# A change to a kernel

A Trainium2 kernel in raw Bass. Each change is traced through the code before it is run; then its result is given, and at the end why.

## The inputs

From the reference program:

~~~python
D_MODEL = 1024
BATCH = 1
SEQ = 256
DEPTH = 1
DEC_BATCH = 8
DEC_SEQ = 8
PAST_LEN = 2048
PAGE_SIZE = 128
N_META = 16
HEAD_DIM = 64
A_WIDTH = D_MODEL // 2
A_HEADS = A_WIDTH // HEAD_DIM
B_WIDTH = D_MODEL // 2
B_HEADS = B_WIDTH // HEAD_DIM
W_LORA = 64
A_LORA = 64
G_LORA = 128
A_PROJ = 3 * A_WIDTH + W_LORA + A_LORA + G_LORA
B_PROJ = 3 * B_WIDTH + B_HEADS
P_TOTAL = A_PROJ + B_PROJ + 2 * D_MODEL
N_GROUPS = 4
EXP_PER_GROUP = 8
N_EXPERTS = N_GROUPS * EXP_PER_GROUP
TOP_K_IN_GROUP = 2
EXPERT_FF = D_MODEL // 4
Q_BLOCK = 128
RMS_EPS = 1e-6
GN_EPS = 64e-5
NEG_INF = -1e30
kernel_name = 'rwkv7_fox_gated_hier_moe_step'
~~~

The reference program's inputs, by name, type and shape:

~~~text
x_prompt: float32 [1, 256, 1024]
x_sample: float32 [8, 8, 1024]
cache_k: float32 [1, 160, 128, 8, 64]
cache_v: float32 [1, 160, 128, 8, 64]
cache_logf: float32 [1, 160, 128, 8]
state_rwkv: float32 [1, 8, 8, 64, 64]
state_shift: float32 [1, 8, 1792]
page_table: int32 [8, 16]
meta_tokens: float32 [16, 1024]
ln1_w: float32 [1, 1024]
w_in: float32 [1, 1024, 5384]
rwkv_mu: float32 [1, 1792]
rwkv_w0: float32 [1, 512]
rwkv_w2: float32 [1, 64, 512]
rwkv_a0: float32 [1, 512]
rwkv_a2: float32 [1, 64, 512]
rwkv_g2: float32 [1, 128, 512]
rwkv_k_k: float32 [1, 512]
rwkv_k_a: float32 [1, 512]
rwkv_r_k: float32 [1, 8, 64]
rwkv_lnx_w: float32 [1, 512]
rwkv_lnx_b: float32 [1, 512]
fox_q_norm: float32 [1, 64]
fox_k_norm: float32 [1, 64]
fox_f_bias: float32 [1, 8]
proj_a: float32 [1, 512, 1024]
proj_b: float32 [1, 512, 1024]
w_out: float32 [1, 1024, 1024]
ln2_w: float32 [1, 1024]
router_grp: float32 [1, 1024, 4]
router_exp: float32 [1, 1024, 32]
exp_w1: float32 [1, 32, 1024, 256]
exp_w3: float32 [1, 32, 1024, 256]
exp_w2: float32 [1, 32, 256, 1024]
ln_f: float32 [1024]
~~~

## The kernel

This version passes the check below. Parts that the changes do not touch are left out, as marked.

~~~python
import itertools
import math
import concourse.bass as bass
from concourse import mybir
from contextlib import ExitStack
DM, SEQ, NMETA, HD = 1024, 256, 16, 64
DB, DS = 8, 8
PAGE, NPAGES = 128, 16
AW = BW = DM // 2
NH = AW // HD
NPAIR = NH // 2
LORA, GL = 64, 128
AP_ = 3 * AW + 2 * LORA + GL
NG, EPG, FF = 4, 8, 256
NE = NG * EPG
LP = NMETA + SEQ
NS = DB * DS
T = LP + NS
P = 128
KT = DM // P
# ... lines 21 to 26 stand in the diff
LAST = LP % CH
NCH = LP // CH + 1
DECAY = math.exp(-0.5)
RMS_EPS, GN_EPS, NEG = 1e-6, 64e-5, -1e30
SLOTS, SLOT = 8, 2048
CAP = 32
# ... lines 33 to 38 stand in the diff
class Chain:
    def __init__(self, eng, sem):
        self.eng, self.sem, self.n, self.at = eng, sem, 0, 0
    def __call__(self, ins):
        ins.then_inc(self.sem, 1)
        self.n += 1
        self.eng.wait_ge(self.sem, self.at + self.n)
# ... lines 46 to 48 left out
class Space:
    def __init__(self, tensor, lo, hi):
        self.t, self.at, self.hi = tensor, lo, hi
    def __call__(self, *shape, parts=P):
        n = math.prod(shape)
        assert self.at + n <= self.hi, (self.at, n, self.hi)
        v = self.t[0:parts, self.at:self.at + n]
        self.at += n
        if len(shape) > 1:
            names = [f"d{i}" for i in range(len(shape))]
            v = v.rearrange(f"p ({' '.join(names)}) -> p {' '.join(names)}",
                            **{a: s for a, s in zip(names[1:], shape[1:])})
        return v
def bc(ap, axis, n):
    shape = list(ap.shape)
    return ap.unsqueeze(axis).broadcast_to(shape[:axis] + [n] + shape[axis:])
def build(nc, A, O):
    f32, i32 = mybir.dt.float32, mybir.dt.int32
    ALU, ACT, AX = mybir.AluOpType, mybir.ActivationFunctionType, mybir.AxisListType
    add, sub, mult, vmax, vmin = ALU.add, ALU.subtract, ALU.mult, ALU.max, ALU.min
    ctx = ExitStack()
    sems = {}
    def S(name):
        if name not in sems:
            sems[name] = nc.alloc_semaphore(name=name)
        return sems[name]
# ... lines 75 to 78 left out
    with ctx:
        NF = 53024
        arena = ctx.enter_context(nc.sbuf_tensor("arena", [P, NF], f32))
        pt_row = ctx.enter_context(nc.sbuf_tensor("pt_row", [1, DB * NPAGES], i32))
        pt_col = ctx.enter_context(nc.sbuf_tensor("pt_col", [P, 1], i32))
        bank = [ctx.enter_context(nc.psum_tensor(f"bank{i}", [P, 512], f32)) for i in range(8)]
# ... lines 85 to 87 left out
        ident = keep(P)
        ones = keep(P)
        headones = keep(P)
        tri_tok = keep(P)
# ... lines 92 to 98 left out
        xnT = keep(KT, T)
# ... lines 100 to 103 left out
        base = keep.at
# ... lines 105 to 108 left out
        ln_row = A["ln_rows"]
# ... lines 110 to 133 left out
        ss, ms, rt, rstd = (small[:, i * NT:(i + 1) * NT] for i in range(4))
# ... lines 135 to 154 left out
        def page_load(eng, tile, n, src, page, sem):
            eng.dma_start(tile[n:P:4, :], src[bass.ds(page, 1)].rearrange("a (p j) n -> (a p) (j n)", j=4))\
                .then_inc(sem, 16)
        def load_pages(sp, s, pages):
# ... lines 159 to 168 stand in the diff
            n, a = divmod(j, 2)
            if a == 0 and ks[0] == 0:
# ... lines 171 to 177 stand in the diff
            n = QUAD * q + QE * part + j
            return n if n < FIRST else (n - FIRST) % QUAD
        def expert_load(sp, q, part, j):
            s = load_slot(q, part, j)
            sp.dma_start(wslot[s], A["w_exp"][QE * q + j, part]).then_inc(full[s], 16)
# ... lines 183 to 185 left out
        with nc.Block("proj") as block:
            @block.sync
            def _(sp):
                sp.dma_start(xt[0:NMETA, 0, :], A["meta"]).then_inc(S("x_in0"), 16)
                sp.dma_start(xt[NMETA:P, 0, :], A["xp"][0:P - NMETA, :]).then_inc(S("x_in0"), 16)
                sp.dma_start(xt[:, 1, :], A["xp"][P - NMETA:2 * P - NMETA, :]).then_inc(S("x_in1"), 16)
                sp.dma_start(xt[0:NMETA, 2, :], A["xp"][2 * P - NMETA:SEQ, :]).then_inc(S("x_in2"), 16)
                sp.dma_start(xt[NMETA:ROWS[2], 2, :], A["xs"]).then_inc(S("x_in2"), 16)
                sp.dma_start(lnb, ln_row[0, :].partition_broadcast(P)).then_inc(S("ln_in"), 16)
# ... lines 195 to 209 left out
            def _(pool):
                ch = Chain(pool, S("pool_self"))
                def mask(ap, pattern, op, fill, basev, cmul):
                    ch(nc.gpsimd.affine_select(out=ap, in_=ap, compare_op=op, fill=fill, base=basev,
                                               pattern=pattern, channel_multiplier=cmul))
# ... lines 215 to 643 left out
        with nc.Block("rwkv_pre") as block:
# ... lines 645 to 721 left out
            def _(act):
                def gate_out(j):
# ... lines 724 to 730 stand in the diff
# ... lines 731 to 866 left out
        with nc.Block("rwkv_pairs") as block:
# ... lines 868 to 1120 left out
            def _(act):
                cp = lambda out, in_, **k: nc.scalar.activation(out, in_, ACT.Copy, **k)
                b3 = lambda b: bank[b][:, 0:NT * P].rearrange("p (j t) -> p j t", j=NT)
                for g in range(NPAIR):
                    act.wait_ge(S("w_alT"), g + 1)
                    cp(al_tm[:, g], b3(0), scale=-1.0).then_inc(S("w_al_sb"), 1)
                    act.wait_ge(S("w_vT"), g + 1)
                    cp(v_tm[:, g], b3(1)).then_inc(S("w_v_sb"), 1)
                    act.wait_ge(S("w_beT"), g + 1)
                    cp(be_tm[:, g], b3(6)).then_inc(S("w_bk_sb"), 1)
                    act.wait_ge(S("w_bkT"), g + 1)
                    cp(ke_tm[:, g], b3(7)).then_inc(S("w_bk_sb"), 1)
                qv = lambda g: qb[:, g].rearrange("p h j a c -> p (h j) a c")[:, :, 1, :]
                for g in range(NPAIR):
                    act.wait_ge(S("w_t_sb"), g + 1)
                    cp(qv(g), bank[2 * g][:, 0:192].rearrange("p (a c) -> p a c", c=CH)).then_inc(S("w_q_sb"), 1)
# ... lines 1137 to 1139 left out
                    cp(bvn[:, g], b3(2 * g + 1)).then_inc(S("w_bv_sb"), 1)
                def gate_out(j, b):
                    n = j - GT_PRE
# ... lines 1143 to 1149 stand in the diff
                        cp(qv(g), bank[2 * g + 1][:, 0:384].rearrange("p (a s c) -> p a s c", s=2, c=CH)[:, :, 1, :])\
# ... lines 1151 to 1154 left out
                for g in range(NPAIR):
                    act.wait_ge(S("w_s0T"), g + 1)
                    cp(s0c[:, g].rearrange("p b v -> p (b v)"), bank[2 * g][:, :]).then_inc(S("w_s0_sb"), 1)
                wv = wt.rearrange("p g j (i c) -> p (g j) i c", i=4)
                act.wait_ge(S("w_wt"), 1)
                for i in (2, 3):
                    cp(wv[:, :, i, :], bank[i][:, 0:384].rearrange("p (a c) -> p a c", c=CH)).then_inc(S("w_wt_sb"), 1)
                for g in range(NPAIR):
                    act.wait_ge(S("w_x"), g + 1)
                    cp(um[:, g], b3(4 + g)).then_inc(S("w_x_sb"), 1)
                for g in range(NPAIR + 1):
                    if g < NPAIR:
                        act.wait_ge(S("w_os"), g + 1)
                        cp(ar[:, AL, g, LP:T], bank[5][:, 0:NS]).then_inc(S("w_os_sb"), 1)
# ... lines 1169 to 1181 left out
            def _(dve):
                ch = Chain(dve, S("w_dve"))
                TT, STT = nc.vector.tensor_tensor, nc.vector.scalar_tensor_tensor
# ... lines 1185 to 1267 left out
        free_k = free_o + NPAIR * TW - (TW - T)
# ... lines 1269 to 1271 left out
        mark_k1 = sp5.at
# ... lines 1273 to 1281 left out
        after = low(P)
# ... lines 1283 to 1290 left out
        mx, nm, sums, rs = (early(n) for n in (5, 1, 5, 2))
# ... lines 1292 to 1299 left out
        with nc.Block("rwkv_post") as block:
# ... lines 1301 to 1386 left out
            def _(act):
                def gate_out(j):
                    n = j - GT_PAIRS
# ... lines 1390 to 1396 stand in the diff
                gate_out(GT_PAIRS)
# ... lines 1398 to 1448 left out
        valid = ident.rearrange("p (g c) -> p g c", g=NPAIR)[:, :, 0:2 * DS]
        vpool = [S(f"v_full{m}") for m in range(4)]
        vneed = lambda b, m: (vpool[m], 64 * b) if b else (full[4 + m], first_fill[4 + m] + 64)
# ... lines 1452 to 1458 stand in the diff
            def _(sp):
# ... lines 1460 to 1467 left out
                sp.dma_start(gsb, gates_dram.rearrange("j p t -> p j t")).then_inc(gates_in, 16)
# ... lines 1469 to 1585 left out
            def _(dve):
# ... lines 1587 to 1592 left out
                def turn_bias(b):
                    src = bass.AP(rsuf.tensor, rsuf.offset + b * NPAGES * NH, [rsuf.ap[0], [NH, NPAGES], [1, 32]])
# ... lines 1595 to 1645 left out
                scale_out(DB - 1)
# ... lines 1647 to 1672 stand in the diff
        sp7 = Space(arena, free_o - NPAIR * T, free_k)
        ohg, w4, eg = (sp7(NT, NG) for _ in range(3))
        el = sp7(NT, NG, EPG)
# ... lines 1676 to 1682 left out
        ss, ms, rt, rstd = (small[:, i * NT:(i + 1) * NT] for i in range(4))
        rt_x = small[:, 4 * NT:4 * NT + 1]
        jk = x2
        np_i = ctx.enter_context(nc.sbuf_tensor("np_i", [1, 1], i32))
        gop_i = ctx.enter_context(nc.sbuf_tensor("gop_i", [1, MAXOV], i32))
# ... lines 1688 to 1698 stand in the diff
                for j in range(QE):
# ... lines 1700 to 1706 left out
                for j in range(QE):
# ... lines 1708 to 1714 stand in the diff
                for d in range(ND):
                    b0 = 2 * (d % 4)
# ... lines 1717 to 1720 left out
                        pe.wait_ge(S("tg_sb"), 2 * (d - 4) + 2)
# ... lines 1722 to 1732 stand in the diff
                            if k % 2 == 0:
                                pe.wait_ge(full[n], mfills[n])
# ... lines 1735 to 1766 stand in the diff
                turn_x2(0)
                out_proj(2, range(KT // 2))
# ... lines 1769 to 1785 stand in the diff
            def _(act):
                act.wait_ge(gates_in, 16)
                for d in range(ND):
                    nc.scalar.activation(gsb[:, 2 * d:2 * d + 2, :], gsb[:, 2 * d:2 * d + 2, :], ACT.Sigmoid)\
# ... lines 1790 to 1805 stand in the diff
                nc.scalar.activation(e12, e12, ACT.Exp).then_inc(S("e12_out"), 1)
            @block.gpsimd
            def _(pool):
# ... lines 1809 to 1816 left out
# ... lines 1817 to 1826 stand in the diff
                for d in range(ND):
                    b0 = 2 * (d % 4)
                    if d >= 2:
                        dve.wait_ge(S("m_ready"), d - 1)
# ... lines 1831 to 1837 stand in the diff
                                   nc.vector.tensor_reduce)
# ... lines 1839 to 1880 stand in the diff
# ... lines 1881 to 1884 left out
                dve.wait_ge(S("rconst"), 1)
                def first(x, m, d, w, oh):
# ... lines 1887 to 1889 left out
                    ch(TT(oh, w, bc(wm, 2, x.shape[2]), eq))
                g4 = lg[:, :, 0:NG]
                ch(TR(gm, g4, AX.X, vmax))
# ... lines 1893 to 1899 stand in the diff
                first(sel, m1, desc, w8, oh1)
                ch(STT(out=sel2, in0=oh1, scalar=NEG, in1=sel, op0=mult, op1=add))
# ... lines 1902 to 1922 left out
                ch(STT(out=posm, in0=bank[7][:, 0:NT * NE].rearrange("p (i g e) -> p i g e", i=NT, g=NG), scalar=1.0,
                       in1=pick, op0=add, op1=mult))
# ... lines 1925 to 1931 stand in the diff
        xg = sp9(2, KT, P)
        gT = sp9(NT, P)
        sig, hid = sp9(FF), sp9(FF)
        hT = sp9(2, P)
        yg = sp9(DM)
# ... lines 1937 to 1946 left out
        def freed(q, part, j):
            n = order.index((q, part, j))
            pq, pp_, _ = [order[m] for m in range(n) if load_slot(*order[m]) == load_slot(q, part, j)][-1]
# ... lines 1950 to 1956 stand in the diff
                for q, part, j in order[FIRST:]:
                    sp.wait_ge(*freed(q, part, j))
                    expert_load(sp, q, part, j)
                    if (q, part, j) == (OVQ, 2, QE - 1):
# ... lines 1961 to 1963 left out
                        with sp.Fori(0, n_pass) as p:
                            e = sp.value_load(gop_i[0:1, bass.ds(p, 1)], min_val=0, max_val=NE - 1)
                            sp.wait_ge(S("o_free"), p + 1)
                            for part in range(3):
# ... lines 1968 to 1992 stand in the diff
                        pe.wait_ge(S("xg_sb"), 2 * q)
                    gather(xg[:, q % 2], gsel[:, q], "xg_ps")
# ... lines 1995 to 2010 left out
# ... lines 2011 to 2023 stand in the diff
# ... lines 2024 to 2041 left out
# ... lines 2042 to 2048 stand in the diff
                def overflow(p):
# ... lines 2050 to 2068 left out
                    for half in range(2):
                        for f in range(2):
                            mm = nc.tensor.matmul(bank[4 + half][:, :], hT[:, f, :],
                                                  ow[2][:, f * DM + half * 512:f * DM + (half + 1) * 512],
                                                  start=(f == 0), stop=(f == 1))
# ... lines 2074 to 2084 stand in the diff
                for q in range(NQD):
                    hidden(q, 0)
                    if q:
                        scatter(q - 1)
# ... lines 2089 to 2095 stand in the diff
                            overflow(p)
                    if q < NQD - 1:
# ... lines 2098 to 2103 stand in the diff
                    for half in range(2):
                        act.wait_ge(S(wait), v + half + 1)
                        nc.scalar.activation(dst(half), bank[src + half][:, :], ACT.Copy).then_inc(S(done), 1)
# ... lines 2107 to 2124 left out
                for q in range(NQD):
                    act.wait_ge(S(used[1]), q + 1)
                    if q:
                        act.wait_ge(S("hid_ready"), q)
# ... lines 2129 to 2135 stand in the diff
                            overflow(p)
                    if q < NQD - 1:
# ... lines 2138 to 2140 left out
                        act.wait_ge(S("y_ps"), 2 * q)
# ... lines 2142 to 2157 stand in the diff
            def _(dve):
# ... lines 2159 to 2166 left out
                def weigh(q):
# ... lines 2168 to 2172 left out
                    ch(nc.vector.tensor_tensor(vw, v, bc(flat(wexp, e4), 3, CAP), mult))
# ... lines 2174 to 2186 stand in the diff
                    ch(TS(novf, tot, float(CAP), None, ALU.is_gt))
# ... lines 2188 to 2218 left out
                def overflow(p):
# ... lines 2220 to 2231 stand in the diff
                select(1)
                overflow_table()
                for q in range(NQD):
# ... lines 2235 to 2242 left out
                    ch(nc.vector.tensor_tensor(hid, bank[2][:, 0:FF], sig, mult))
# ... lines 2244 to 2269 stand in the diff
                accumulate(NQD - 1, (2,))
# ... lines 2271 to 2274 left out
def kernel(**inputs):
# ... lines 2276 to 2317 left out
    A, O, maps = {}, {}, {}
# ... lines 2319 to 2321 left out
        A[n] = nc.dram_tensor("in_" + n, a.shape, _mybir.dt.from_np(a.dtype), kind="ExternalInput").ap()
    for n, s in outs.items():
        O[n] = nc.dram_tensor("out_" + n, s, _mybir.dt.float32, kind="ExternalOutput").ap()
    A["cn_dram"] = nc.dram_tensor("cn_dram", (NS, NH), _mybir.dt.float32, kind="Internal").ap()
# ... lines 2326 to 2334 left out
~~~

## The check

Each version is built for the chip and then run in the instruction-level simulator with its race detector on. The run must end, and the outputs must be finite and agree with the reference within bounds. A version can fail by a data race, a semaphore race, a deadlock, NaN or inf, wrong values, a read of memory that it has not written, or a refusal by the build. The simulator fills memory that was never written with NaN and refuses most reads of bytes that still belong to an earlier tile. The race detector takes semaphore waits and drains, with what follows from them, as order. Queue order serves between TensorE's matmuls and transposes, except in the row-tile case below; on another engine it does not order a compute instruction's write after an earlier compute instruction's read, whatever the distance. It also counts as data races, when nothing orders them, two engines on one PSUM bank and 32-partition quadrant, reads included; two matmuls from different row tiles of one tiling mode into one bank and quadrant; and two Pool instructions in which different Q7 cores both read or both write the same 16 partitions, the cores being counted from each operand's start partition. A wait on an engine's compute instruction covers its earlier compute instructions. Most reads of SBUF or PSUM bytes last written under another tensor's name are refused, padding included.

## Change 1, to the kernel above

~~~diff
--- before.py
+++ after.py
@@ -21,6 +21,9 @@
 ROWS = [P, P, T - 2 * P]
 NT = len(ROWS)
 ATILES = AP_ // P
+TM = T - NMETA
+TROWS = [P, P, TM - 2 * P]
+HALF = DM // 2
 ZC = 1 + LP + DB * (1 + DS)
 TW = NT * P
 CH = 32
@@ -33,6 +36,7 @@
 QE = P // CAP
 NQD = NE // QE
 MAXOV = 2 * (T - NMETA) // (CAP + 1)
+assert TROWS[2] == P // 2 and NS == TROWS[2]
 MU, W0, A0, KK, KA, RK, LNW, LNB = (0, ATILES, ATILES + 4, ATILES + 8, ATILES + 12, ATILES + 16,
                                     ATILES + 20, ATILES + 24)
 NPRM = ATILES + 28
@@ -159,10 +163,10 @@
             src = A["ck"] if s < 4 else A["cv"]
             for n in range(4):
                 page_load(sp, slot[s], n, src, pages[n], full[s])
-        gates_dram = nc.dram_tensor("gates_dram", (2 * (DM // P), P, T), f32, kind="Internal").ap()
+        gates_dram = nc.dram_tensor("gates_dram", (2 * (DM // P), P, TM), f32, kind="Internal").ap()
         NGT = 2 * (DM // P)
         GT_PRE, GT_LEVELS, GT_SAMPLES, GT_PAIRS = 6, 10, 12, 14
-        stage = [arena[:, NF - (2 - i) * T:NF - (1 - i) * T] for i in range(2)]
+        stage = [arena[:, NF - (2 - i) * T:NF - (2 - i) * T + TM] for i in range(2)]
         def merge_load(n):
             return A["w_proj"][n] if n < 4 else A["w_out"][n - 4]
         def gate_mm(pe, j, b, ks):
@@ -171,7 +175,7 @@
                 pe.wait_ge(full[n], first_fill[n])
             w = slot[n].rearrange("p (k a n) -> p k a n", k=KT, a=2)
             for k in ks:
-                mm = nc.tensor.matmul(bank[b][:, 0:T], w[:, k, a, :], xnT[:, k, :], start=(k == 0), stop=(k == KT - 1))
+                mm = nc.tensor.matmul(bank[b][:, 0:TM], w[:, k, a, :], xnT[:, k, NMETA:T], start=(k == 0), stop=(k == KT - 1))
             return mm
         QUAD, FIRST = 3 * QE, len(wslot)
         def load_slot(q, part, j):
@@ -724,7 +728,7 @@
                     act.wait_ge(S("gt_ps"), j + 1)
                     if j >= 2:
                         act.wait_ge(S(f"gt_out{j % 2}"), 16 * (j // 2))
-                    nc.scalar.activation(stage[j % 2], bank[6 + j % 2][:, 0:T], ACT.Copy).then_inc(S("gt_sb"), 1)
+                    nc.scalar.activation(stage[j % 2], bank[6 + j % 2][:, 0:TM], ACT.Copy).then_inc(S("gt_sb"), 1)
                 act.wait_ge(S("z12_ready"), 2)
                 nc.scalar.activation(thw[0:LORA, :], z12[0:LORA, :], ACT.Tanh).then_inc(S("th_ready"), 1)
                 nc.scalar.activation(sgl, z13, ACT.Sigmoid).then_inc(S("sgl_ready"), 1)
@@ -1143,7 +1147,7 @@
                     act.wait_ge(S("w_gt"), n + 1)
                     if n >= 2:
                         act.wait_ge(S(f"w_gt_out{j % 2}"), 16 * (n // 2))
-                    cp(stage[j % 2], bank[b][:, 0:T]).then_inc(S("w_gt_sb"), 1)
+                    cp(stage[j % 2], bank[b][:, 0:TM]).then_inc(S("w_gt_sb"), 1)
                 for n in (2, 3):
                     for g in range(NPAIR):
                         act.wait_ge(S("w_t_sb"), NPAIR * (n - 1) + g + 1)
@@ -1390,7 +1394,7 @@
                     act.wait_ge(S("p_gt"), n + 1)
                     if n >= 2:
                         act.wait_ge(S(f"p_gt_out{j % 2}"), 16 * (n // 2))
-                    nc.scalar.activation(stage[j % 2], bank[6 + j % 2][:, 0:T], ACT.Copy).then_inc(S("p_gt_sb"), 1)
+                    nc.scalar.activation(stage[j % 2], bank[6 + j % 2][:, 0:TM], ACT.Copy).then_inc(S("p_gt_sb"), 1)
                 for g in range(NPAIR):
                     act.wait_ge(S("oc_ready"), g + 1)
                     nc.scalar.activation(osq[:, g, :], oo[:, g, :], ACT.Square).then_inc(S("osq_ready"), 1)
@@ -1452,7 +1456,7 @@
         cache_fills = [kneed(DB - 1, m) for m in range(4)] + [first_fill[4 + m] + 64 for m in range(4)]
         def page_part(s, n):
             return s[:, n * BW:(n + 1) * BW]
-        gsb = Space(arena, free_k, mark_k1)(NGT, T)
+        gsb = Space(arena, free_k, mark_k1)(NGT, TM)
         gates_in = nc.alloc_semaphore(name="gates_in")
         with nc.Block("cache") as block:
             @block.sync
@@ -1647,26 +1651,36 @@
                 keep_out(DB - 1)
         retire()
         sp6 = Space(arena, free_o - NPAIR * T, free_k)
-        mT = sp6(KT, T)
+        mT = sp6(KT, TM)
         sp6 = Space(arena, free_k, tail - SLOT)
-        h2 = sp6(NT, DM)
+        NHT = 2 * NT - 1
+        h2 = sp6(NHT, HALF)
         mark6 = sp6.at
-        sp6.at += NGT * T - NT * DM
-        tga, tgb = (sp6(2, T) for _ in range(2))
+        sp6.at += NGT * TM - NHT * HALF
+        tga, tgb = (sp6(2, TM) for _ in range(2))
         mark_t = sp6.at
-        xt6 = sp6(NT, DM)
+        xt6 = sp6(NHT, HALF)
         lnb2 = sp6(DM)
+        lnb3 = sp6(HALF)
+        pair, tri2 = sp6(P), sp6(P)
+        UP, DN = slice(0, P // 2), slice(P // 2, P)
         mfills = [f + 16 for f in cache_fills]
         ND = DM // P
         sp7 = Space(arena, mark6, tail - SLOT)
-        x2 = sp7(NT, DM)
-        x2T = xnT
+        x2 = sp7(NHT, HALF)
+        x2T = xnT[:, :, 0:TM]
+        def turned_part(i, half, b):
+            if i < NT - 1:
+                return (x2T[:, 4 * half:4 * half + 4, i * P:(i + 1) * P],
+                        bank[b][:, :].rearrange("p (k t) -> p k t", k=4))
+            return (x2T[:, :, i * P:TM].rearrange("p (h k) t -> p k h t", h=2)[:, 2 * half:2 * half + 2],
+                    bank[b][:, 0:2 * P].rearrange("p (k h t) -> p k h t", k=2, h=2))
+        tile_of = lambda a, i: a[:, 2 * i:2 * i + 2, :].rearrange("p a n -> p (a n)") if i < NT - 1 else a[:, NHT - 1, :]
         E_ = NG + NE
         wr = q_all.rearrange("p b g c -> p (b g c)")[:, 0:KT * E_].rearrange("p (k e) -> p k e", k=KT)
         lg = sp7(NT, E_)
         desc = sp7(EPG)
         iot = sp7(P)
-        tokmask = sp7(NT)
         one32 = sp7(NE)
         assert sp7.at <= mark_t
         mark7 = sp7.at
@@ -1688,11 +1702,11 @@
         with nc.Block("merge") as block:
             @block.sync
             def _(sp):
-                sp.dma_start(xt6[0:NMETA, 0, :], A["meta"]).then_inc(S("xr_in"), 16)
-                sp.dma_start(xt6[NMETA:P, 0, :], A["xp"][0:P - NMETA, :]).then_inc(S("xr_in"), 16)
-                sp.dma_start(xt6[:, 1, :], A["xp"][P - NMETA:2 * P - NMETA, :]).then_inc(S("xr_in"), 16)
-                sp.dma_start(xt6[0:NMETA, 2, :], A["xp"][2 * P - NMETA:SEQ, :]).then_inc(S("xr_in"), 16)
-                sp.dma_start(xt6[NMETA:ROWS[2], 2, :], A["xs"]).then_inc(S("xr_in"), 16)
+                for i in range(NT - 1):
+                    sp.dma_start(tile_of(xt6, i), A["xp"][i * P:(i + 1) * P, :]).then_inc(S("xr_in"), 16)
+                for r, c in ((UP, slice(0, HALF)), (DN, slice(HALF, DM))):
+                    sp.dma_start(xt6[r, NHT - 1, :], A["xs"][:, c]).then_inc(S("xr_in"), 16)
+                    sp.dma_start(lnb3[r, :], ln_row[1, c].partition_broadcast(P // 2)).then_inc(S("ln2_in"), 16)
                 sp.dma_start(lnb2, ln_row[1, :].partition_broadcast(P)).then_inc(S("ln2_in"), 16)
                 sp.dma_start(wr, A["w_r"]).then_inc(S("wr_in"), 16)
                 expert_load(sp, 0, 2, QE - 1)
@@ -1708,7 +1722,7 @@
                     if j < QE - 1:
                         sp.wait_ge(S("out_k"), 2 * j + 2)
                     else:
-                        sp.wait_ge(S("ho_ps"), 2 * NT)
+                        sp.wait_ge(S("ho_ps"), NHT)
                     expert_load(sp, 0, 1, j)
             @block.tensor
             def _(pe):
@@ -1722,11 +1736,11 @@
                     w = slot[n].rearrange("p (d a k n) -> p d a k n", d=2, a=2, k=4)
                     for a, src in enumerate((gate, obT)):
                         for k in range(4):
-                            mm = nc.tensor.matmul(bank[b0 + a][:, 0:T], w[:, d % 2, a, k, :], src[:, k, :],
+                            mm = nc.tensor.matmul(bank[b0 + a][:, 0:TM], w[:, d % 2, a, k, :], src[:, k, NMETA:T],
                                                   start=(k == 0), stop=(k == 3))
                         mm.then_inc(S("mg_ps"), 1)
                 def out_proj(i, ks):
-                    r = ROWS[i]
+                    r = TROWS[i]
                     for k in ks:
                         n = 4 + k // 2
                         if i == 0:
@@ -1735,32 +1749,37 @@
                             pe.wait_ge(S("m_ready"), ND if k == KT - 1 else ND - 1)
                         w = slot[n].rearrange("p (k n) -> p k n", k=2)
                         for half in range(2):
-                            mm = nc.tensor.matmul(bank[2 * i + half][0:r, :], mT[:, k, i * P:i * P + r],
-                                                  w[:, k % 2, half * 512:(half + 1) * 512],
+                            out = bank[2 * i + half][:, :] if i < NT - 1 else bank[4][(UP, DN)[half], :]
+                            mm = nc.tensor.matmul(out, mT[:, k, i * P:i * P + r],
+                                                  w[:, k % 2, half * HALF:(half + 1) * HALF],
                                                   start=(k == 0), stop=(k == KT - 1))
-                            if k == KT - 1:
+                            if k == KT - 1 and (half or i < NT - 1):
                                 mm.then_inc(S("ho_ps"), 1)
                         if i == NT - 1 and k < KT - 1:
                             mm.then_inc(S("out_k"), 1)
                 tbank, lbank = (6, 0, 2), (6, 0, 2)
                 def turn_x2(i):
-                    n = ROWS[i]
                     pe.wait_ge(S("x2_ready"), i + 1)
                     for half in range(2):
-                        for k in range(4):
-                            kk = 4 * half + k
-                            mm = nc.tensor.transpose(bank[tbank[i] + half][:, k * P:k * P + n],
-                                                     x2[0:n, i, kk * P:(kk + 1) * P], ident[0:n, 0:n])
+                        for k in range(4 if i < NT - 1 else 2):
+                            n, c = (2 * i + half, k) if i < NT - 1 else (NHT - 1, 2 * half + k)
+                            mm = nc.tensor.transpose(bank[tbank[i] + half][:, k * P:(k + 1) * P],
+                                                     x2[:, n, c * P:(c + 1) * P], ident)
                         mm.then_inc(S("x2T_ps"), 1)
+                def pair_sums(name, b, col):
+                    pe.wait_ge(S(name), NT)
+                    nc.tensor.matmul(bank[b][:, col:col + 1], pair, ss[:, NT - 1:NT], start=True, stop=True)\
+                        .then_inc(S("pair_ps"), 1)
                 def logits(i):
-                    n = ROWS[i]
+                    n = TROWS[i]
                     if i == 0:
                         pe.wait_ge(S("wr_in"), 16)
                     pe.wait_ge(S("x2T_a"), i + 1)
                     pe.wait_ge(S("x2T_b"), i + 1)
                     for k in range(KT):
-                        mm = nc.tensor.matmul(bank[lbank[i]][0:n, 0:E_], x2T[:, k, i * P:i * P + n], wr[:, k, :],
-                                              start=(k == 0), stop=(k == KT - 1))
+                        for r in (slice(0, P),) if i < NT - 1 else (UP, DN):
+                            mm = nc.tensor.matmul(bank[lbank[i]][r, 0:E_], x2T[:, k, i * P:i * P + n], wr[:, k, :],
+                                                  start=(k == 0), stop=(k == KT - 1))
                     mm.then_inc(S("lg_ps"), 1)
                 out_proj(0, range(KT))
                 out_proj(1, range(KT))
@@ -1769,17 +1788,22 @@
                 logits(0)
                 turn_x2(1)
                 out_proj(2, range(KT // 2, KT))
+                pe.wait_ge(S("rconst"), 1)
                 logits(1)
+                pair_sums("ss2", 5, 0)
                 turn_x2(2)
                 logits(2)
                 pe.wait_ge(S("pick_ready"), 1)
                 fe = lambda i: pick[:, i].rearrange("p g e -> p (g e)")
                 for i in range(NT):
                     for k in range(i + 1):
-                        nc.tensor.matmul(bank[7][:, i * NE:(i + 1) * NE], tri_tok if k == i else ones, fe(k),
+                        r = slice(0, TROWS[k])
+                        nc.tensor.matmul(bank[7][:, i * NE:(i + 1) * NE],
+                                         (ones if k < i else tri_tok if k < NT - 1 else tri2)[r, :], fe(k)[r, :],
                                          start=(k == 0), stop=(k == i))
                 for k in range(NT):
-                    mm = nc.tensor.matmul(bank[7][:, NT * NE:(NT + 1) * NE], ones, fe(k),
+                    r = slice(0, TROWS[k])
+                    mm = nc.tensor.matmul(bank[7][:, NT * NE:(NT + 1) * NE], ones[r, :], fe(k)[r, :],
                                           start=(k == 0), stop=(k == NT - 1))
                 mm.then_inc(S("cnt_ps"), 1)
             @block.scalar
@@ -1790,16 +1814,14 @@
                         .then_inc(S("sgm_sb"), 1)
                 act.wait_ge(S("rz"), 1)
                 nc.scalar.activation(rt_x, ones[:, 0:1], ACT.Sqrt)
-                for i, n in enumerate(ROWS):
-                    act.wait_ge(S("h2_sb"), 2 * i + 2)
-                    nc.scalar.activation(jk[0:n, i, :], h2[0:n, i, :], ACT.Square,
-                                         accum_out=ss[0:n, i:i + 1]).then_inc(S("ss2"), 1)
+                for i in range(NT):
+                    act.wait_ge(S("h2_sb"), min(2 * i + 2, NHT))
+                    nc.scalar.activation(tile_of(jk, i), tile_of(h2, i), ACT.Square,
+                                         accum_out=ss[:, i:i + 1]).then_inc(S("ss2"), 1)
                     act.wait_ge(S("ms2"), i + 1)
                     nc.scalar.activation(rt[:, i:i + 1], ms[:, i:i + 1], ACT.Sqrt).then_inc(S("rt2"), 1)
                     act.wait_ge(S("x2T_ps"), 2 * i + 2)
-                    nc.scalar.activation(x2T[:, 4:8, i * P:i * P + n],
-                                         bank[(6, 0, 2)[i] + 1][:, :].rearrange("p (k t) -> p k t", k=4)[:, :, 0:n],
-                                         ACT.Copy).then_inc(S("x2T_b"), 1)
+                    nc.scalar.activation(*turned_part(i, 1, (6, 0, 2)[i] + 1), ACT.Copy).then_inc(S("x2T_b"), 1)
                 act.wait_ge(S("eg_in"), 1)
                 nc.scalar.activation(eg, eg, ACT.Exp).then_inc(S("eg_out"), 1)
                 act.wait_ge(S("e12_in"), 1)
@@ -1817,10 +1839,10 @@
                 ch(nc.gpsimd.iota(iot, pattern=[[1, P]], base=0, channel_multiplier=0,
                                   allow_small_or_imprecise_dtypes=True))
                 ch(nc.gpsimd.memset(one32, 1.0))
-                ch(nc.gpsimd.memset(tokmask, 1.0))
-                for pat, b, m in (([[P, NT]], -NMETA, 1), ([[-P, NT]], T - 1, -1)):
-                    ch(nc.gpsimd.affine_select(out=tokmask, in_=tokmask, compare_op=ALU.is_ge, fill=0.0, base=b,
-                                               pattern=pat, channel_multiplier=m))
+                for n in range(2):
+                    h = slice(n * P // 2, (n + 1) * P // 2)
+                    ch(nc.gpsimd.tensor_tensor(pair[:, h], ident[:, UP], ident[:, DN], add))
+                    ch(nc.gpsimd.tensor_copy(tri2[:, h], tri_tok[:, UP]))
                 pool.sem_inc(S("rconst"), 1)
             @block.vector
             def _(dve):
@@ -1831,7 +1853,7 @@
                     dve.wait_ge(S("sgm_sb"), d + 1)
                     for a, tgx in enumerate((tga, tgb)):
                         dve.wait_ge(S("mg_ps"), 2 * d + a + 1)
-                        nc.vector.tensor_tensor(tgx[:, d % 2, :], bank[b0 + a][:, 0:T], gsb[:, 2 * d + a, :], mult)\
+                        nc.vector.tensor_tensor(tgx[:, d % 2, :], bank[b0 + a][:, 0:TM], gsb[:, 2 * d + a, :], mult)\
                             .then_inc(S("tg_sb"), 1)
                 ch = Chain(dve, S("route_dve"))
                 TT, TS, STT, TR = (nc.vector.tensor_tensor, nc.vector.tensor_scalar, nc.vector.scalar_tensor_tensor,
@@ -1839,42 +1861,37 @@
                 eq = ALU.is_equal
                 ch(nc.vector.memset(ss, 1.0))
                 dve.sem_inc(S("rz"), 1)
-                dve.wait_ge(S("xr_in"), 80)
+                dve.wait_ge(S("xr_in"), 64)
                 def residual(i):
-                    r = ROWS[i]
-                    for half in range(2):
-                        c = slice(half * 512, (half + 1) * 512)
-                        dve.wait_ge(S("ho_ps"), 2 * i + half + 1)
-                        TT(h2[0:r, i, c], bank[2 * i + half][0:r, :], xt6[0:r, i, c], add).then_inc(S("h2_sb"), 1)
+                    for n in range(2 * i, min(2 * i + 2, NHT)):
+                        dve.wait_ge(S("ho_ps"), n + 1)
+                        TT(h2[:, n, :], bank[n][:, :], xt6[:, n, :], add).then_inc(S("h2_sb"), 1)
                 def norm(i):
-                    n = ROWS[i]
-                    dve.wait_ge(S("ss2"), i + 1)
-                    if i == NT - 1:
-                        ch(nc.vector.memset(x2[:, i, :], 0.0))
-                    ch(TS(ms[:, i:i + 1], ss[:, i:i + 1], 1.0 / DM, RMS_EPS, mult, add))
+                    if i < NT - 1:
+                        dve.wait_ge(S("ss2"), i + 1)
+                        sums = ss[:, i:i + 1]
+                    else:
+                        dve.wait_ge(S("pair_ps"), 1)
+                        sums = bank[5][:, 0:1]
+                    ch(TS(ms[:, i:i + 1], sums, 1.0 / DM, RMS_EPS, mult, add))
                     dve.sem_inc(S("ms2"), 1)
                     dve.wait_ge(S("rt2"), i + 1)
                     ch(nc.vector.reciprocal(rstd[:, i:i + 1], rt[:, i:i + 1]))
                     if i == 0:
-                        dve.wait_ge(S("ln2_in"), 16)
-                    STT(out=x2[0:n, i, :], in0=h2[0:n, i, :], scalar=rstd[0:n, i:i + 1], in1=lnb2[0:n, :],
-                        op0=mult, op1=mult).then_inc(S("x2_ready"), 1)
+                        dve.wait_ge(S("ln2_in"), 48)
+                    STT(out=tile_of(x2, i), in0=tile_of(h2, i), scalar=rstd[:, i:i + 1],
+                        in1=lnb2 if i < NT - 1 else lnb3, op0=mult, op1=mult).then_inc(S("x2_ready"), 1)
                 def turned(i):
-                    n = ROWS[i]
                     dve.wait_ge(S("x2T_ps"), 2 * i + 1)
-                    nc.vector.tensor_copy(x2T[:, 0:4, i * P:i * P + n],
-                                          bank[(6, 0, 2)[i]][:, :].rearrange("p (k t) -> p k t", k=4)[:, :, 0:n])\
-                        .then_inc(S("x2T_a"), 1)
+                    nc.vector.tensor_copy(*turned_part(i, 0, (6, 0, 2)[i])).then_inc(S("x2T_a"), 1)
                 def logits(i):
-                    n = ROWS[i]
                     dve.wait_ge(S("lg_ps"), i + 1)
-                    ch(nc.vector.tensor_copy(lg[0:n, i, :], bank[(6, 0, 2)[i]][0:n, 0:E_]))
+                    ch(nc.vector.tensor_copy(lg[:, i, :], bank[(6, 0, 2)[i]][:, 0:E_]))
                 residual(0)
                 norm(0)
                 residual(1)
                 turned(0)
                 norm(1)
-                ch(nc.vector.memset(lg, 0.0))
                 logits(0)
                 turned(1)
                 residual(2)
@@ -1893,7 +1910,6 @@
                 ch(TT(eg, g4, bc(gm, 2, NG), sub))
                 dve.sem_inc(S("eg_in"), 1)
                 first(g4, gm, desc[:, EPG - NG:EPG], w4, ohg)
-                ch(TT(ohg, ohg, bc(tokmask, 2, NG), mult))
                 ch(TT(el, lg[:, :, NG:].rearrange("p i (g e) -> p i g e", g=NG), bc(ohg, 3, EPG), mult))
                 ch(TR(sel, el.rearrange("p i g e -> p i e g"), AX.X, add))
                 ch(TR(m1, sel, AX.X, vmax))
@@ -1925,7 +1941,7 @@
                 ch(TS(posm, posm, -1.0, None, add))
                 ch(nc.vector.tensor_copy(tot, bank[7][:, NT * NE:(NT + 1) * NE]))
         retire()
-        gsel = Space(arena, mark7, mark_t + NT * DM)(NQD, NT, P)
+        gsel = Space(arena, mark7, mark_t + NHT * HALF)(NQD, NT, P)
         gselw = sp7(2, NT, P)
         otmp = sp7(NT, P)
         sp9 = Space(arena, mark_x, base)
@@ -1950,7 +1966,7 @@
             return (S(used[pp_]), pq + 1) if pp_ < 2 else (S("y_ps"), 2 * pq + 2)
         OVQ = 3
         used = ("w13a_used", "w13b_used")
-        ybank = (0, 1, 2, 3, 6, 7)
+        ybank = (0, 1, 2, 3, 6)
         with nc.Block("moe") as block:
             @block.sync
             def _(sp):
@@ -1968,25 +1984,39 @@
                                 sp.dma_start(ow[part], A["w_exp"][bass.ds(e, 1), part]
                                              .rearrange("a p n -> (a p) n")).then_inc(ofull[part], 16)
                 sp.dma_start(lnb2, ln_row[2, :].partition_broadcast(P)).then_inc(S("lnf_in"), 16)
-                sp.wait_ge(S("y_ready"), 1)
-                sp.dma_start(O["y_p"][0:P - NMETA, :], x2[NMETA:P, 0, :]).then_inc(S("y_out"), 16)
-                sp.wait_ge(S("y_ready"), 2)
-                sp.dma_start(O["y_p"][P - NMETA:2 * P - NMETA, :], x2[:, 1, :]).then_inc(S("y_out"), 16)
-                sp.wait_ge(S("y_ready"), 3)
-                sp.dma_start(O["y_p"][2 * P - NMETA:SEQ, :], x2[0:NMETA, 2, :]).then_inc(S("y_out"), 16)
-                sp.dma_start(O["y_s"], x2[NMETA:ROWS[2], 2, :]).then_inc(S("y_out"), 16)
+                for r, c in ((UP, slice(0, HALF)), (DN, slice(HALF, DM))):
+                    sp.dma_start(lnb3[r, :], ln_row[2, c].partition_broadcast(P // 2)).then_inc(S("lnf_in"), 16)
+                for i in range(NT - 1):
+                    sp.wait_ge(S("y_ready"), i + 1)
+                    sp.dma_start(O["y_p"][i * P:(i + 1) * P, :], tile_of(x2, i)).then_inc(S("y_out"), 16)
+                sp.wait_ge(S("y_ready"), NT)
+                for r, c in ((UP, slice(0, HALF)), (DN, slice(HALF, DM))):
+                    sp.dma_start(O["y_s"][:, c], x2[r, NHT - 1, :]).then_inc(S("y_out"), 16)
                 sp.wait_ge(S("y_out"), 64)
             @block.tensor
             def _(pe):
                 pe.sem_inc(S("o_free"), 1)
                 def gather(dst, lhs_sel, name):
+                    for k in range(4):
+                        for half, r in enumerate((UP, DN)):
+                            nc.tensor.matmul(bank[half][:, k * P:(k + 1) * P], x2[r, NHT - 1, k * P:(k + 1) * P],
+                                             lhs_sel[r, NT - 1, :], start=(k == 0), stop=False)
                     for half in range(2):
                         for k in range(4):
-                            kk = 4 * half + k
-                            for i in range(NT):
-                                mm = nc.tensor.matmul(bank[half][:, k * P:(k + 1) * P], x2[:, i, kk * P:(kk + 1) * P],
-                                                      lhs_sel[:, i, :], start=(i == 0), stop=(i == NT - 1))
+                            for i in range(NT - 1):
+                                mm = nc.tensor.matmul(bank[half][:, k * P:(k + 1) * P],
+                                                      x2[:, 2 * i + half, k * P:(k + 1) * P], lhs_sel[:, i, :],
+                                                      start=False, stop=(k == 3 and i == NT - 2))
                         mm.then_inc(S(name), 1)
+                def spread(n, dst):
+                    i, half = divmod(n, 2)
+                    if i < NT - 1:
+                        return nc.tensor.matmul(dst[:, :], gT[:, i, :], yg[:, half * HALF:(half + 1) * HALF],
+                                                start=True, stop=True)
+                    for half, r in enumerate((UP, DN)):
+                        mm = nc.tensor.matmul(dst[r, :], gT[:, i, r], yg[:, half * HALF:(half + 1) * HALF],
+                                              start=True, stop=True)
+                    return mm
                 def gather_quad(q):
                     pe.wait_ge(S("gsel_ready"), q + 1)
                     if q:
@@ -2011,13 +2041,10 @@
                 def scatter(q):
                     pe.wait_ge(S("gT_sb"), q + 1)
                     pe.wait_ge(S("yg_sb"), 2 * q + 2)
-                    for i in range(NT):
-                        for half in range(2):
-                            m = 6 * q + 2 * i + half
-                            if i:
-                                pe.wait_ge(S("hacc"), m - 1)
-                            nc.tensor.matmul(bank[6 + half][:, :], gT[:, i, :], yg[:, half * 512:(half + 1) * 512],
-                                             start=True, stop=True).then_inc(S("ys_ps"), 1)
+                    for n in range(NHT):
+                        if n >= 2:
+                            pe.wait_ge(S("hacc"), NHT * q + n - 1)
+                        spread(n, bank[6 + n % 2]).then_inc(S("ys_ps"), 1)
                 def outputs(q):
                     pe.wait_ge(S("hid_ready"), q + 1)
                     if q:
@@ -2042,7 +2069,7 @@
                     mm = None
                     pe.wait_ge(S("gw_ready"), q + 1)
                     if q:
-                        pe.wait_ge(S("hacc"), 6 * q)
+                        pe.wait_ge(S("hacc"), NHT * q)
                     for i in range(NT):
                         mm = nc.tensor.transpose(bank[6][:, i * P:(i + 1) * P], gselw[:, q % 2, i, :], ident)
                     mm.then_inc(S("gT_ps"), 1)
@@ -2074,11 +2101,8 @@
                         mm.then_inc(S("o_y_ps"), 1)
                     pe.wait_ge(S("o_gT_sb"), p + 1)
                     pe.wait_ge(S("o_yg_sb"), p * 2 + 2)
-                    for i in range(NT):
-                        for half in range(2):
-                            nc.tensor.matmul(bank[ybank[2 * i + half]][:, :], gT[:, i, :],
-                                             yg[:, half * 512:(half + 1) * 512],
-                                             start=True, stop=True).then_inc(S("o_ys_ps"), 1)
+                    for n in range(NHT):
+                        spread(n, bank[ybank[n]]).then_inc(S("o_ys_ps"), 1)
                     pe.wait_ge(S("o_done"), p + 1)
                     pe.sem_inc(S("o_free"), 1)
                 gather_quad(0)
@@ -2089,7 +2113,7 @@
                     hidden(q, 1)
                     if q == OVQ:
                         pe.wait_ge(S("hid_ready"), q + 1)
-                        pe.wait_ge(S("hacc"), 6 * q)
+                        pe.wait_ge(S("hacc"), NHT * q)
                         pe.wait_ge(S("ovt_ready"), 1)
                         n_pass = pe.value_load(np_i[0:1, 0:1], min_val=1, max_val=MAXOV)
                         with pe.Fori(0, n_pass) as p:
@@ -2098,6 +2122,9 @@
                         gather_quad(q + 1)
                     outputs(q)
                 scatter(NQD - 1)
+                pe.wait_ge(S("ss3"), NT)
+                nc.tensor.matmul(bank[5][:, 0:1], pair, ss[:, NT - 1:NT], start=True, stop=True)\
+                    .then_inc(S("pair_f"), 1)
             @block.scalar
             def _(act):
                 def halves(src, dst, wait, done, v):
@@ -2129,7 +2156,7 @@
                     nc.scalar.activation(sig, bank[2][:, 0:FF], ACT.Sigmoid).then_inc(S("sig_ready"), 1)
                     if q == OVQ:
                         act.wait_ge(S("hid_ready"), q + 1)
-                        act.wait_ge(S("ys_ps"), 6 * q)
+                        act.wait_ge(S("ys_ps"), NHT * q)
                         act.wait_ge(S("ovt_ready"), 1)
                         n_pass = act.value_load(np_i[0:1, 0:1], min_val=1, max_val=MAXOV)
                         with act.Fori(0, n_pass) as p:
@@ -2142,16 +2169,16 @@
                     nc.scalar.activation(hT.rearrange("p f t -> p (f t)"), bank[3][:, 0:FF], ACT.Copy)\
                         .then_inc(S("hT_sb"), 1)
                     if q:
-                        act.wait_ge(S("ys_ps"), 6 * q)
+                        act.wait_ge(S("ys_ps"), NHT * q)
                     halves(4, ygh, "y_ps", "yg_sb", 2 * q)
                     act.wait_ge(S("gT_ps"), q + 1)
                     nc.scalar.activation(gT, bank[6][:, 0:NT * P].rearrange("p (i t) -> p i t", i=NT), ACT.Copy)\
                         .then_inc(S("gT_sb"), 1)
                 nc.scalar.activation(rt_x, ones[:, 0:1], ACT.Sqrt)
-                for i, n in enumerate(ROWS):
-                    act.wait_ge(S("hacc"), 6 * (NQD - 1) + 2 * i + 2)
-                    nc.scalar.activation(jk[0:n, i, :], h2[0:n, i, :], ACT.Square,
-                                         accum_out=ss[0:n, i:i + 1]).then_inc(S("ss3"), 1)
+                for i in range(NT):
+                    act.wait_ge(S("hacc"), NHT * (NQD - 1) + min(2 * i + 2, NHT))
+                    nc.scalar.activation(tile_of(jk, i), tile_of(h2, i), ACT.Square,
+                                         accum_out=ss[:, i:i + 1]).then_inc(S("ss3"), 1)
                     act.wait_ge(S("ms3"), i + 1)
                     nc.scalar.activation(rt[:, i:i + 1], ms[:, i:i + 1], ACT.Sqrt).then_inc(S("rt3"), 1)
             @block.vector
@@ -2174,13 +2201,11 @@
                     dve.sem_inc(S("gw_ready"), 1)
                 def accumulate(q, tiles=range(NT)):
                     if q:
-                        dve.wait_ge(S("hacc"), 6 * q + 2 * tiles[0])
+                        dve.wait_ge(S("hacc"), NHT * q + 2 * tiles[0])
                     for i in tiles:
-                        r = ROWS[i]
-                        for half in range(2):
-                            c = slice(half * 512, (half + 1) * 512)
-                            dve.wait_ge(S("ys_ps"), 6 * q + 2 * i + half + 1)
-                            nc.vector.tensor_tensor(h2[0:r, i, c], h2[0:r, i, c], bank[6 + half][0:r, :], add)\
+                        for n in range(2 * i, min(2 * i + 2, NHT)):
+                            dve.wait_ge(S("ys_ps"), NHT * q + n + 1)
+                            nc.vector.tensor_tensor(h2[:, n, :], h2[:, n, :], bank[6 + n % 2][:, :], add)\
                                 .then_inc(S("hacc"), 1)
                 TT, TS, TR = nc.vector.tensor_tensor, nc.vector.tensor_scalar, nc.vector.tensor_reduce
                 def overflow_table():
@@ -2220,12 +2245,9 @@
                     dve.wait_ge(S("o_sig"), p + 1)
                     ch(nc.vector.tensor_tensor(ohid, bank[2][:, 0:FF], sig, mult))
                     nc.vector.tensor_tensor(ohid, ohid, bank[2][:, FF:2 * FF], mult).then_inc(S("o_hid"), 1)
-                    for i, r in enumerate(ROWS):
-                        for half in range(2):
-                            c = slice(half * 512, (half + 1) * 512)
-                            dve.wait_ge(S("o_ys_ps"), p * 6 + 2 * i + half + 1)
-                            ch(nc.vector.tensor_tensor(h2[0:r, i, c], h2[0:r, i, c],
-                                                       bank[ybank[2 * i + half]][0:r, :], add))
+                    for n in range(NHT):
+                        dve.wait_ge(S("o_ys_ps"), p * NHT + n + 1)
+                        ch(nc.vector.tensor_tensor(h2[:, n, :], h2[:, n, :], bank[ybank[n]][:, :], add))
                     dve.sem_inc(S("o_done"), 1)
                     overflow_rows()
                 select(0)
@@ -2244,26 +2266,31 @@
                     nc.vector.tensor_tensor(hid, hid, bank[2][:, FF:2 * FF], mult).then_inc(S("hid_ready"), 1)
                     if q == OVQ:
                         overflow_rows()
-                        dve.wait_ge(S("hacc"), 6 * q)
+                        dve.wait_ge(S("hacc"), NHT * q)
                         n_pass = dve.value_load(np_i[0:1, 0:1], min_val=1, max_val=MAXOV)
-                        before, per = ch.n, 18
+                        before, per = ch.n, 17
                         with dve.Fori(0, n_pass) as p:
                             ch.n, ch.at = 0, p * per + before
                             overflow(p)
                             assert ch.n == per, ch.n
                         ch.at, ch.n = n_pass * per + before, 0
                 def mean(i):
-                    dve.wait_ge(S("ss3"), i + 1)
-                    ch(TS(ms[:, i:i + 1], ss[:, i:i + 1], 1.0 / DM, RMS_EPS, mult, add))
+                    if i < NT - 1:
+                        dve.wait_ge(S("ss3"), i + 1)
+                        sums = ss[:, i:i + 1]
+                    else:
+                        dve.wait_ge(S("pair_f"), 1)
+                        sums = bank[5][:, 0:1]
+                    ch(TS(ms[:, i:i + 1], sums, 1.0 / DM, RMS_EPS, mult, add))
                     dve.sem_inc(S("ms3"), 1)
                 def result(i):
-                    n = ROWS[i]
                     dve.wait_ge(S("rt3"), i + 1)
                     ch(nc.vector.reciprocal(rstd[:, i:i + 1], rt[:, i:i + 1]))
                     if i == 0:
-                        dve.wait_ge(S("lnf_in"), 16)
-                    nc.vector.scalar_tensor_tensor(out=x2[0:n, i, :], in0=h2[0:n, i, :], scalar=rstd[0:n, i:i + 1],
-                                                   in1=lnb2[0:n, :], op0=mult, op1=mult).then_inc(S("y_ready"), 1)
+                        dve.wait_ge(S("lnf_in"), 48)
+                    nc.vector.scalar_tensor_tensor(out=tile_of(x2, i), in0=tile_of(h2, i), scalar=rstd[:, i:i + 1],
+                                                   in1=lnb2 if i < NT - 1 else lnb3, op0=mult, op1=mult)\
+                        .then_inc(S("y_ready"), 1)
                 accumulate(NQD - 1, (0, 1))
                 mean(0)
                 result(0)
~~~

### Trace

1. Hunks in order.
- Constants: TM=320, TROWS=[128,128,64], HALF=512, plus an assert (64==64, NS=64).
- `gates_dram`, `stage`, `gate_mm`, three `gate_out` copies and `gsb` go from T=336 to TM columns.
- Merge layout: `mT` goes to TM columns; `h2`, `xt6`, `x2` become five half-tiles (NHT=5). New names are `lnb3`, `pair`, `tri2`, `turned_part`, `tile_of`; `tokmask` goes.
- Merge sync: xr_in has 4 DMAs, ln2_in has 3, and the last slot wait is ho_ps 5.
- Merge PE: tile 2 output goes to bank 4 by partition halves. Transposes, logits, `pair_sums` on bank 5, and counts on bank 7 change.
- Merge ACT, Pool and DVE follow that layout.
- Moe: `gsel` bound, `ybank`, outputs, `gather`, `spread`, hacc/ys_ps/o_ys_ps counts, `per` 17, and a final pair sum on bank 5.

2. Space, in floats from free_k. `h2` takes 0..2560 and `x2` 2560..5120. `tga` takes 5120..5760 and `tgb` 5760..6400=mark_t. `xt6` ends at 8960, `lnb2` at 9984, `lnb3` at 10496, `pair`+`tri2` at 10752. The old layout reached 5376+1344+3072+1024=10816, so it fits. `lg`, `desc`, `iot`, `one32` take 108+8+128+32 and end at 5396=mark7. `gsel` needs 8*3*128=3072 and ends at 8468, under mark_t+2560=8960 and below `lnb2`.

3. Do Pool's `iot`/`one32` writes hit live `tga`? They now lie in `tga[0]` (5120..5440). The old ones lay in `tgb`, ending at 6423, and crossed its two slots at 6384. Pool's sum lines are left out, so its wait is not visible; one sum reads both `tga` and `tgb`, so no new reader appears. `lg` is written by DVE after lg_ps, which follows m_ready.

4. Is `h2` written over `gsb` still being read? `residual(0)` waits ho_ps 1, raised at k=7 after `pe.wait_ge(S("m_ready"), ND ...)`. That comes after Pool consumed the tg products, so DVE's reads of `gsb` are complete.

5. Tile 2 projection. `bank[4][(UP, DN)[half], :]` with K=128, M=64 gives two column tiles in different quadrants, each with its own start at k=0. The Trainium skill's PSUM page puts the clear at bank × quadrants written, so neither half clears the other. ho_ps gets 2+2+1=5. The inc sits on the DN matmul, issued last, and matmuls complete in program order. `residual(2)` has range(4,5), waits 5 and reads bank 4 on all 128 partitions, all written. `xt6[:,4]` is filled by the two `xs` DMAs; xr_in=4*16=64 matches, and ln2_in=48 matches three DMAs.

6. Norm of tile 2. ACT squares `h2[:,4]` after h2_sb 5, giving half sums per partition. `pair[k,m]=ident[k,m%64]+ident[k,m%64+64]` is 1 where k≡m mod 64, so bank 5 holds the full sum on both halves. The last bank 5 reader was the DVE product of d=6, before h2_sb, before ss2 3. Pool wrote `pair` before rconst, and PE waits for rconst. DVE has one PSUM input here, which is legal.

7. Can `pair_sums` deadlock? PE waits ss2 3 after `logits(1)`. ACT needs x2T_ps 4 (`turn_x2(1)`, already issued), then h2_sb 5. DVE's printed order is logits(0), turned(1), residual(2). These need lg_ps 1, x2T_ps 3 and ho_ps 5, all issued earlier on PE. `logits(1)` needs x2T_a 2 and x2T_b 2, neither behind `pair_ps`. The order after residual(2) is left out, but either placement of norm(2) against DVE logits(1) finishes, since PE issues lg_ps 2 before pair_ps.

8. Transposes of tile 2. Chunk c=2*half+k yields t 0..63 as feature block c and t 64..127 as block 4+c. `turned_part` maps k,h,t to h*4+(2*half+k). For c=3, h=1 the destination is block 7, which is correct. Banks 2,3 columns 0..255 are written and exactly those are read.

9. Logits of tile 2 write UP and DN of bank 2 with the same 64 tokens, K=128. The removed `memset(lg, 0.0)` and x2 memset leave no hole: `lg[:, i, :]` is copied on all partitions, and `x2[:,4]` is written on all. `ss` is fully written as well.

10. Counts. Rows of tile 2 are duplicates. The matmuls use `[r, :]` with r=0..63, so each token counts once. `tri2` repeats columns 0..63 of `tri_tok`, so partitions 64..127 receive the same positions. Bank 7 sees K=128 then K=64 from row 0. These are different tiling modes, not two row tiles of one mode, and program-order completion serves. No meta tokens or padding rows remain, so dropping `tokmask` is consistent.

11. `gather`. UP goes only to bank 0 and DN only to bank 1, so two 64-row tiles never share a bank. At k=0 start clears each bank's bits; k=1..3 with start=False meet clear bits and overwrite. The later K=128 matmuls find set bits and add. The final stop is at k=3, i=1. UP rows supply features 0..511 and DN rows 512..1023, both with the duplicated `gsel` rows. Does bank 1 being written before bank 0 is finished lack a wait? `gather_quad` waits xg_sb 2q, covering both copies. In overflow, the previous pass ended with o_done, and the first follows hid_ready.

12. `spread`. n=0..3 are full tiles; n=4 writes UP and DN of one bank with `gT[:, 2, r]`. In `scatter`, n=2 waits hacc 5q+1 and n=4 waits 5q+3, each the previous reader of that bank. For n=0, gT_sb frees bank 6. For n=1, bank 7's old read (n=3 of q-1) is covered by hacc 5q before the transposes. At q=7 the last ys_ps is 40.

13. Counts elsewhere. DVE's accumulate waits 5q, and for `(2,)` 35+4=39, reached by tiles 0 and 1. ACT waits 35+min(6,5)=40 for tile 2. Overflow loses one chained add, 18→17, and `assert ch.n == per` agrees. o_ys_ps rises by 5 per pass, matching `p * NHT`. Overflow banks 0,1,2,3,6 are the old ones less 7.

14. Final norm. Bank 5 was last read by ACT's `halves(4, ...)` for q=7. PE waited yg_sb 16 in `scatter(7)` before the pair matmul. pair_f follows ss3 3, which needs ms3 2 but not ms3 3, so no cycle exists. ACT's write of `jk`=`x2` follows ys_ps of q=7 through hacc, past the last gather on PE. lnf_in 48 and y_out 64 match three and four DMAs.

15. Gates. `stage` slots stay T apart with TM used. The stores are left out; their shapes now match 320 on both sides. `src[:, k, NMETA:T]` has 320 columns, the same tokens as xnT 16..336.

16. Weighing: no fault was found. The riskiest new access is the 64-row partial gather mixed with 128-row accumulation in banks 0 and 1. It closes on `for half, r in enumerate((UP, DN))` with `bank[half]`, which keeps row tiles in separate banks, and on `start=(k == 0)`. Residual risk sits in left-out lines that might still assume T or six half-tiles. The forecast is that the version passes.

Verdict before the run: it passes the check (chance of passing: 84 in 100).

### Result

The version passed the check. It also gave the right result on a Trainium2 chip.

## Why change 1 passed

A near version deadlocked:

~~~text
DeadlockException: Deadlock detected!
simulate(): machine quiescent with 52 timeline(s) still parked — deadlock:
  core 0 I-8469: parked on SemWait { wait: SyncWait { sync_type: semaphore, id: 121, ant_name: Some("out_k"), wait_mode: sem_ge_imm, wait_value: Some(2), wait_reg: None }, receive_overhead_ns: 0 }
  core 0 I-8595: parked on SemWait { wait: SyncWait { sync_type: semaphore, id: 125, ant_name: Some("x2_ready"), wait_mode: sem_ge_imm, wait_value: Some(1), wait_reg: None }, receive_overhead_ns: 29 }
~~~

From that version to this one (the hunks that bear on the fault; 5 others are left out):

~~~diff
--- before.py
+++ after.py
@@ -1858,5 +1862,5 @@
                 ch(nc.vector.memset(ss, 1.0))
                 dve.sem_inc(S("rz"), 1)
-                dve.wait_ge(S("xr_in"), 80)
+                dve.wait_ge(S("xr_in"), 64)
                 def residual(i):
                     for n in range(2 * i, min(2 * i + 2, NHT)):
~~~

The layout change replaced five `xr_in` loads with four: two `xp` tiles through `tile_of(xt6, i)` and two `xs` halves. Each adds 16, so the semaphore tops out at 64. The line that keeps the merge block alive is `dve.wait_ge(S("xr_in"), 64)`, which stands before `residual(0)`.

The near version kept `dve.wait_ge(S("xr_in"), 80)`, a value that four loads cannot reach. DVE then never runs `residual(0)` or `norm(0)`, so `x2_ready` never reaches 1. PE parks in `turn_x2(0)`, which is I-8595's wait for `x2_ready` 1. The transposes of tile 0 and all of `out_proj(2, ...)` follow on PE, so `out_k` never rises. I-8469, waiting for `out_k` 2, fits the sync wait `sp.wait_ge(S("out_k"), 2 * j + 2)` at j=0. The message prints two of 52 parked timelines and not the DVE one, but the printed counts force it: four loads of 16 cannot reach 80. The rule comes from the code: increments times 16 must reach the waited value.

The other hunks between the two versions are not printed, so what they change cannot be judged here. The skill's PSUM page calls two engines on one bank and quadrant at once a collision, reads included. In the version that passed, `bank[b]` for tile 2 is bank 2 for DVE and bank 3 for ACT.

The trace in hindsight. Step 5 decided the point that the near version broke: "xr_in=4*16=64 matches". Recounted, two `xp` and two `xs` loads give 64, and `ln2_in` gets three loads, 48. Step 8 covers how tile 2 is turned, with banks 2 and 3 read over columns 0..255, though it does not mention that separate banks keep ACT and DVE apart.

Steps 3 and 4 lean on Pool's sum lines, step 7 on DVE's order after `residual(2)`, and step 15 on the gate stores, all left out. The pass in the simulator settles these for its run. The separate chip run gave the right result.

To carry over. When a layout change alters how many DMAs fill a buffer, recount the loads on that semaphore times 16 and compare with every wait on it. When two engines evacuate one tile, check that their reads fall in different PSUM banks or quadrants, or are ordered.
